# A change to a kernel

A Trainium2 kernel in raw Bass. Each change is traced through the code before it is run; then its result is given, and at the end why.

## The inputs

From the reference program:

~~~python
D_MODEL = 2048
BATCH = 1
SEQ = 256
DEPTH = 1
ATTN_HEAD_DIM = 128
ATTN_HEADS = D_MODEL // ATTN_HEAD_DIM
ATTN_WIDTH = ATTN_HEADS * ATTN_HEAD_DIM
MOBA_BLOCK = 256
MOBA_TOPK = 3
QUERY_CHUNK = 32
SSM_EXPAND = 2
SSM_INNER = SSM_EXPAND * D_MODEL
SSM_HEAD_DIM = 64
SSM_HEADS = SSM_INNER // SSM_HEAD_DIM
SSM_GROUPS = 8
SSM_STATE = 128
SSM_CONV = 4
SSM_CHUNK = 128
SSM_CONV_DIM = SSM_INNER + 2 * SSM_GROUPS * SSM_STATE
N_BRANCHES = 2
D_FF = 4 * D_MODEL
IN_SPLITS = (ATTN_WIDTH, ATTN_WIDTH, ATTN_WIDTH, SSM_INNER, SSM_CONV_DIM, SSM_HEADS, N_BRANCHES * D_MODEL)
IN_COLS = 3 * ATTN_WIDTH + SSM_INNER + SSM_CONV_DIM + SSM_HEADS + N_BRANCHES * D_MODEL
EPS = 1e-6
NEG_INF = -1e30
kernel_name = "hybrid_moba_ssd_gated_block"
_drawn_inputs = setup_inputs
def setup_inputs(seed: int = 0) -> dict:
    key = jax.random.key(seed)
    ks = jax.random.split(key, 18)
    f32 = jnp.float32
    def normal(k, shape, scale):
        return jax.random.normal(k, shape, f32) * scale
    x = normal(ks[0], (BATCH, SEQ, D_MODEL), 1.0)
    mix_norm_w = 1.0 + normal(ks[1], (DEPTH, D_MODEL), 0.02)
    w_in = normal(ks[2], (DEPTH, D_MODEL, IN_COLS), D_MODEL ** -0.5)
    q_norm_w = 1.0 + normal(ks[3], (DEPTH, ATTN_HEAD_DIM), 0.02)
    k_norm_w = 1.0 + normal(ks[4], (DEPTH, ATTN_HEAD_DIM), 0.02)
    conv_w = normal(ks[5], (DEPTH, SSM_CONV, SSM_CONV_DIM), SSM_CONV ** -0.5)
    conv_b = normal(ks[6], (DEPTH, SSM_CONV_DIM), 0.01)
    dt0 = jnp.exp(jax.random.uniform(ks[7], (DEPTH, SSM_HEADS), f32, math.log(1e-3), math.log(1e-1)))
    dt_bias = dt0 + jnp.log(-jnp.expm1(-dt0))
    a_log = jnp.log(jax.random.uniform(ks[8], (DEPTH, SSM_HEADS), f32, 1.0, 16.0))
    d_skip = 1.0 + normal(ks[9], (DEPTH, SSM_HEADS), 0.02)
    ssm_norm_w = 1.0 + normal(ks[10], (DEPTH, SSM_INNER), 0.02)
    w_attn_out = normal(ks[11], (DEPTH, ATTN_WIDTH, D_MODEL), ATTN_WIDTH ** -0.5)
    w_ssm_out = normal(ks[12], (DEPTH, SSM_INNER, D_MODEL), SSM_INNER ** -0.5)
    w_out = normal(ks[13], (DEPTH, D_MODEL, D_MODEL), D_MODEL ** -0.5)
    mlp_norm_w = 1.0 + normal(ks[14], (DEPTH, D_MODEL), 0.02)
    w_up = normal(ks[15], (DEPTH, D_MODEL, D_FF), D_MODEL ** -0.5)
    w_down = normal(ks[16], (DEPTH, D_FF, D_MODEL), D_FF ** -0.5)
    return {"x": x, "mix_norm_w": mix_norm_w, "w_in": w_in, "q_norm_w": q_norm_w, "k_norm_w": k_norm_w,
            "conv_w": conv_w, "conv_b": conv_b, "dt_bias": dt_bias, "a_log": a_log, "d_skip": d_skip,
            "ssm_norm_w": ssm_norm_w, "w_attn_out": w_attn_out, "w_ssm_out": w_ssm_out, "w_out": w_out,
            "mlp_norm_w": mlp_norm_w, "w_up": w_up, "w_down": w_down}
def setup_inputs(seed=0):
    import zlib
    import numpy as np
    out = dict(_drawn_inputs(seed))
    spreads = {}
    factors = {'mix_norm_w': 3.267,
     'q_norm_w': 8.0,
     'k_norm_w': 8.0,
     'conv_b': 7.886,
     'd_skip': 200.0,
     'ssm_norm_w': 16.128,
     'mlp_norm_w': 10.126}
    for name, (base, spread) in spreads.items():
        noise = np.random.default_rng([zlib.crc32(name.encode()), seed]).standard_normal(out[name].shape)
        drawn = base * np.exp(spread * noise) if base else spread * noise
        out[name] = __import__('jax').numpy.asarray(drawn.astype(out[name].dtype))
    for name, factor in factors.items():
        out[name] = (out[name] * factor).astype(out[name].dtype)
    return out
~~~

## The kernel

This version passes the check below. Parts that the changes do not touch are left out, as marked.

~~~python
import concourse.bass as bass
from concourse import mybir
from contextlib import ExitStack
D = 2048
T = 256
P = 128
NTOK = T // P
HD = 128
NH = D // HD
INNER = 2 * D
SHD = 64
SNH = INNER // SHD
# ... lines 13 to 22 left out
COLS = 512
KT = D // P
UK = 2
US = KT // UK
# ... lines 27 to 32 stand in the diff
B_GATE = 40
B_SSM = 44
B_OUT = 52
B_MLP = 56
def build(nc, x, mix_norm_w, w_in, q_norm_w, k_norm_w, conv_w, conv_b, dt_bias, a_log, d_skip, ssm_norm_w,
# ... lines 38 to 48 left out
    with ctx:
        BASE = 16512
        KB = 1024
# ... lines 52 to 55 left out
        raw = [sb(f"raw{s}", "RAW", 4096 * s, [P, UK, COLS]) for s in range(SLOTS)]
        whi = [sb(f"whi{s}", "HI", 4096 * s, [P, UK, COLS], f32r) for s in range(SLOTS)]
        wlo = [sb(f"wlo{s}", "LO", 4096 * s, [P, UK, COLS], f32r) for s in range(SLOTS)]
        xT_hi = sb("xT_hi", "A", 0, [P, KT, T], f32r)
        xT_lo = sb("xT_lo", "A", 16 * KB, [P, KT, T], f32r)
# ... lines 61 to 93 left out
        x_in = sb("x_in", "E", 0, [P, NTOK, D])
# ... lines 95 to 106 left out
        M = sb("M", "W", 0, [P, HG, P])
# ... lines 108 to 170 left out
        rstd2 = small("rstd2", [P, 2])
        assert BASE + at["W"] + woff[0] <= 229344, (woff[0], 229344 - BASE - at["W"])
        dts = [sb(f"dts{i}", "C", 12 * KB + 512 * i, [P, NTOK, SNH]) for i in range(8)]
        xjunk = [sb(f"xjunk{t}", "B", 8 * KB * t, [P, D]) for t in range(NTOK)]
        X_BANK = [6, 7, 4, 5, 2, 3, 6, 7]
        def x_bank(i, kk):
            return 3 if (i, kk) == (0, 1) else X_BANK[i]
        ps = [ctx.enter_context(nc.psum_tensor(f"ps{i}", [P, 512], f32)) for i in range(8)]
        SETS = [(ps[0], ps[1]), (ps[2], ps[3]), (ps[4], ps[5])]
        def sem(name):
            return ctx.enter_context(nc.semaphore(name))
        raw_in = [sem(f"raw_in{s}") for s in range(SLOTS)]
        half_in = sem("half_in")
        half_hi = sem("half_hi")
        half_lo = sem("half_lo")
        hi_ready = sem("hi_ready")
# ... lines 187 to 193 stand in the diff
        blank_ready = sem("blank_ready")
        const_step = sem("const_step")
        const_ready = sem("const_ready")
        mix_loaded = sem("mix_loaded")
        mix_T = sem("mix_T")
        mix_ready = sem("mix_ready")
# ... lines 200 to 206 stand in the diff
        xsq_done = sem("xsq_done")
        xms_done = sem("xms_done")
        rstd1_ready = sem("rstd1_ready")
# ... lines 210 to 330 left out
        def _(sp):
# ... lines 332 to 375 left out
            def x_turn(m, a):
                sp.wait_ge(x_halved, m - 3)
                if m > 4:
                    sp.wait_ge(c_out, m - 4)
                src = x_half_last if m == 11 else x_half
                sp.dma_start_transpose(x_tiles[:, a, :, :], src[:, a, :, :].rearrange("p c t -> p (c t)")) \
                    .then_inc(x_turned, 16)
            def conv_turns(j, s):
                if s in (0, 1) and 2 <= j <= 12:
                    c_turn(j - 2, s)
                if s in (4, 5) and 7 <= j <= 12:
                    x_turn(j - 3, s - 4)
                if s in (2, 3) and j == 13:
                    c_turn(11, s - 2)
                if s in (6, 7) and j == 13:
                    x_turn(10, s - 6)
                if s in (3, 4) and j == 15:
                    x_turn(11, s - 3)
# ... lines 394 to 406 left out
            def load_block(b, w, row0, col0, gate=None, turn=None, conv=None, q=None, k=None, probs=None, m=None, h=None):
                for s in range(SLOTS if isinstance(b, int) and b == 0 else 0, US):
                    sp.wait_ge(lo_ready, US * b + s - SLOTS + 1)
                    src = w[bass.ds(row0 + s * UK * P, UK * P), bass.ds(col0, COLS)]
                    sp.dma_start(raw[s % SLOTS][:, :, :], src.rearrange("(k p) n -> p k n", p=P)) \
                        .then_inc(raw_in[s % SLOTS], 16)
                    if turn is not None and s >= US - 2:
                        r_turn(turn, s - US + 2)
# ... lines 415 to 418 left out
                    if q is not None and s >= US - 2:
                        q_turn(q, s - US + 2)
# ... lines 421 to 429 left out
            for kk in range(UK):
                sp.dma_start(raw[0][:, kk, :], w_in[kk * P:(kk + 1) * P, Q0:Q0 + COLS]) \
                    .then_inc((half_in, raw_in[0])[kk], 16)
            for s in range(1, SLOTS):
                sp.dma_start(raw[s][:, :, :],
                             w_in[s * UK * P:(s + 1) * UK * P, Q0:Q0 + COLS].rearrange("(k p) n -> p k n", p=P)) \
# ... lines 436 to 442 stand in the diff
            sp.wait_ge(dec_exp, 1)
            for c in range(NTOK):
                sp.dma_start(arows[c, :, :, :].rearrange("g h l -> (g h) l"), acumT[0:SNH, c * P:(c + 1) * P]) \
                    .then_inc(arows_stored, 16)
            for g in range(1, 4):
                load_block(B_QKV + 3 * g, w_in, 0, Q0 + g * COLS, k=g - 1, probs={1: 4 * g - 5} if g > 1 else None)
                load_block(B_QKV + 3 * g + 1, w_in, 0, K0 + g * COLS, probs={2: 4 * g - 4, 7: 4 * g - 3})
                load_block(B_QKV + 3 * g + 2, w_in, 0, V0 + g * COLS, q=g, probs={4: 4 * g - 2})
# ... lines 451 to 497 left out
        @block.tensor
        def _(pe):
# ... lines 500 to 531 stand in the diff
                if later(uses):
                    pe.wait_ge(set_free[k], uses)
                for s in range(from_unit, US):
                    if ready:
                        ready(s)
                    pe.wait_ge(hi_ready, US * b + s + 1)
                    pe.wait_ge(lo_ready, US * b + s + 1)
                    sl = s % SLOTS
                    for t in range(NTOK):
                        for kk in range(UK):
                            kt = kt0 + s * UK + kk
                            dst = SETS[k][t][:, :]
                            xh = hi[:, kt, t * P:(t + 1) * P]
                            xl = lo[:, kt, t * P:(t + 1) * P]
                            mm(dst, xh, whi[sl][:, kk, :], start=(s == 0 and kk == 0), stop=False)
                            mm(dst, xh, wlo[sl][:, kk, :], start=False, stop=False)
                            last = mm(dst, xl, whi[sl][:, kk, :], start=False, stop=(s == US - 1 and kk == UK - 1))
                        if first and t == 0 and s == US - 1:
                            last.then_inc(first, 1)
                    last.then_inc(unit_used, 1)
                    for f in (after or {}).get(s, ()):
                        f()
            def keep_clock(n):
                for _ in range(n):
                    mm(ps[1][:, 0:P], blank[:, :], blank[:, :], start=True, stop=True)
            pe.wait_ge(blank_ready, 1)
            keep_clock(4)
# ... lines 559 to 584 stand in the diff
                    if hh == 0:
                        pe.wait_ge(set_free[2], g + 1)
                    if later(n):
                        pe.wait_ge(aT_lo_done, n)
                    mm(ps[7][:, 0:T], v_st[:, 0, hh * HD:(hh + 1) * HD], probT[:, 0:T], start=True, stop=False)
                    mm(ps[7][:, P:T], v_st[:, 1, hh * HD:(hh + 1) * HD], probT[:, T:T + P], start=False,
# ... lines 591 to 603 left out
            def at_scores(n, hh):
                def f():
                    if later(n):
                        pe.wait_ge(biased, n)
                    mm(ps[6][:, 0:T], qT[:, hh, P:T], kT[:, hh, :], start=True, stop=True)
                    mm(ps[6][:, T:T + P], qT[:, hh, 0:P], kT[:, hh, 0:P], start=True, stop=True).then_inc(scores, 1)
                return f
            def par_transposes():
                pe.wait_ge(par_loaded, 16 * 7)
                pe.wait_ge(xT_lo_done, 6)
                nc.tensor.transpose(ps[4][:, 0:CW_C - MLP_C], prow[0:CW_C - MLP_C, 0, :],
                                    ident[0:CW_C - MLP_C, 0:CW_C - MLP_C])
                for i in range(2):
                    last = nc.tensor.transpose(ps[4][:, 128 * (i + 1):128 * (i + 1) + 96], prow[0:96, 1 + i, :],
                                               ident[0:96, 0:96])
                last.then_inc(par_T, 1)
            def dt_matmuls():
                pe.wait_ge(dtw_hi_done, 1)
                pe.wait_ge(dtw_lo_done, 1)
                mm(ps[6][:, 0:T], dtw_hl[:, 0, :], xT_hi[:, 0, :], start=True, stop=False)
                for kt in range(KT):
                    mm(ps[6][0:SNH, 0:T], dtw_hl[:, kt, 0:SNH], xT_lo[:, kt, :], start=False, stop=False)
                for kt in range(1, KT):
                    last = mm(ps[6][:, 0:T], dtw_hl[:, kt, :], xT_hi[:, kt, :], start=False, stop=(kt == KT - 1))
                last.then_inc(dt_mm, 1)
            def dt_transposes():
                pe.wait_ge(dtT_ready, 1)
                for t in range(NTOK):
                    last = transpose(ps[7][:, t * P:(t + 1) * P], dtT[:, t * P:(t + 1) * P])
                last.then_inc(dt_back, 1)
            def decay_matmuls():
                pe.wait_ge(dt_ready, 1)
                pe.wait_ge(mid_ready, 1)
                mm(ps[6][:, 0:SNH], strict[:, :], la[:, 0, :], start=True, stop=True)
                mm(ps[6][:, SNH:2 * SNH], tri[:, :], la[:, 1, :], start=True, stop=True)
                for c in range(NTOK):
                    mm(ps[6][:, (c + 2) * SNH:(c + 3) * SNH], tri_mid[:, :], la[:, c, :], start=True, stop=True)
                for c in range(NTOK):
                    last = mm(ps[6][0:SNH, T + c * P:T + (c + 1) * P], la[:, c, :], tri_mid[:, :], start=True,
# ... lines 643 to 655 stand in the diff
            pe.wait_ge(dec_exp, 1)
            def qkv_group(g):
                a = attention(g - 1)
                stream(B_QKV + 3 * g, 0, g, xT_hi, xT_lo, after=a[0])
                stream(B_QKV + 3 * g + 1, 1, g, xT_hi, xT_lo, after=a[1])
                stream(B_QKV + 3 * g + 2, 2, g, xT_hi, xT_lo, after=a[2])
# ... lines 662 to 665 left out
            stream(B_CONV, 0, 4, xT_hi, xT_lo, after=a[0])
            stream(B_CONV + 1, 1, 4, xT_hi, xT_lo, after=a[1])
            stream(B_CONV + 2, 0, 5, xT_hi, xT_lo, after=a[2])
            stream(B_CONV + 3, 1, 5, xT_hi, xT_lo)
            with pe.Fori(0, 4) as i:
                stream(B_CONV + 4 + 2 * i, 0, 6 + i, xT_hi, xT_lo)
                stream(B_CONV + 5 + 2 * i, 1, 6 + i, xT_hi, xT_lo)
            def ssd_off(n, g):
                def f():
# ... lines 675 to 678 left out
                    mm(ps[7][:, :], cb01[:, :], xd[:, :, :].rearrange("p h d -> p (h d)"), start=True,
                       stop=True).then_inc(off_mm, 1)
                return f
            def ssd_y(n, c, g):
                def f():
# ... lines 684 to 687 left out
                    for hh in range(HG):
                        last = mm(ps[6][:, hh * SHD:(hh + 1) * SHD], M[:, hh, :], xf[:, hh, :], start=True,
                                  stop=True)
                    last.then_inc(y_mm, 1)
                return f
            def ssd_after(n, c, g):
                def seg():
# ... lines 695 to 697 left out
                    mm(ps[6][:, 0:T - c * P], BTg[:, c * P:(c + 1) * P], CTg[:, c * P:T], start=True,
# ... lines 699 to 704 left out
            def ssd_blocks(j):
                b = B_SSD + 4 * j
                stream(b, 0, 10 + 2 * j, xT_hi, xT_lo, after=ssd_after(4 * j, 0, 2 * j))
                stream(b + 1, 1, 10 + 2 * j, xT_hi, xT_lo, after=ssd_after(4 * j + 1, 1, 2 * j))
                stream(b + 2, 0, 11 + 2 * j, xT_hi, xT_lo, after=ssd_after(4 * j + 2, 0, 2 * j + 1))
                stream(b + 3, 1, 11 + 2 * j, aT_hi, aT_lo, after=ssd_after(4 * j + 3, 1, 2 * j + 1))
# ... lines 711 to 713 left out
            with pe.Fori(0, 2) as i:
                for k in range(2):
                    stream(B_GATE + 2 * i + k, k, 18 + i, xT_hi, xT_lo)
            def m_transposes():
                pe.wait_ge(m_ready, 4)
                for c in range(4):
                    for t in range(NTOK):
                        o = (c % 2) * T + t * P
                        last = transpose(ps[4 + c // 2][:, o:o + P], m_st[:, t, c * P:(c + 1) * P])
                last.then_inc(m_T, 1)
            stream(B_SSM, 0, 20, sT_hi, sT_lo, ready=lambda s: pe.wait_ge(sT_lo_done, 2 * s + 2))
            stream(B_SSM + 1, 1, 20, sT_hi, sT_lo, kt0=KT, ready=lambda s: pe.wait_ge(sT_lo_done, KT + 2 * s + 2))
            def ssm_out(j):
                stream(B_SSM + 2 * j, 0, 20 + j, sT_hi, sT_lo)
                stream(B_SSM + 2 * j + 1, 1, 20 + j, sT_hi, sT_lo, kt0=KT)
# ... lines 729 to 731 left out
            def h_transposes(j):
                def f():
# ... lines 734 to 737 left out
                    for c in range(4):
                        for t in range(NTOK):
                            o = (c % 2) * T + t * P
                            last = transpose(ps[ba + c // 2][:, o:o + P],
                                             h[:, t, j * COLS + c * P:j * COLS + (c + 1) * P])
                    last.then_inc(h_T, 1)
# ... lines 744 to 749 left out
            stream(B_OUT, 0, 24, gT_hi, gT_lo, ready=merged_ready, after={2: [m_transposes]})
            for j in range(1, 4):
                stream(B_OUT + j, j % 2, 24 + j // 2, gT_hi, gT_lo, after={2: [h_transposes(2)]} if j == 3 else None)
# ... lines 753 to 757 left out
            def mlp(q):
                b = B_MLP + 8 * q
                for u in range(4):
                    if later(q) or u:
                        stream(b + u, u % 2, 26 + 4 * q + u // 2, hT_hi, hT_lo)
                    else:
                        stream(b, 0, 26, hT_hi, hT_lo, ready=h_ready, after={1: [h_transposes(3)]})
# ... lines 765 to 769 left out
                stream(b + 4, 0, 28 + 4 * q, fT_hi, fT_lo, ready=ff_ready)
                for d in range(1, 4):
                    stream(b + 4 + d, d % 2, 28 + 4 * q + d // 2, fT_hi, fT_lo, first=t0_used if d == 3 else None)
# ... lines 773 to 775 left out
        def _(act):
            A = nc.scalar.activation
            def split(b, s):
                if s >= US:
                    b, s = b + 1, s - US
                act.wait_ge(raw_in[s % SLOTS], 16 * ((US // SLOTS) * b + s // SLOTS + 1))
                if not (isinstance(b, int) and b == 0 and s < SLOTS):
                    act.wait_ge(unit_used, US * b + s - SLOTS + 1)
                A(whi[s % SLOTS][:, :, :], raw[s % SLOTS][:, :, :], ACT.Copy).then_inc(hi_ready, 1)
            def steps(b, work=None, last=False, early=None):
                for s in range(US):
                    for f in (early or {}).get(s, ()):
                        f()
                    if not (last and s + LEAD >= US):
                        split(b, s + LEAD)
                    for f in (work or {}).get(s, ()):
# ... lines 792 to 800 stand in the diff
            act.wait_ge(mix_T, 1)
# ... lines 802 to 826 stand in the diff
            def dtw_round():
                act.wait_ge(dtw_loaded, 16)
                A(dtw_hl[:, :, 0:SNH], dtw[:, :, :], ACT.Copy).then_inc(dtw_hi_done, 1)
# ... lines 830 to 834 left out
            def evac_qk(g, i, st):
                def f():
                    block_done(B_QKV + 3 * g + i)
# ... lines 838 to 841 left out
                    A(st[:, 0, :], SETS[i][0][:, :], ACT.Copy, scale=rstd1[:, 0:1])
                    A(st[:, 1, :], SETS[i][1][:, :], ACT.Copy, scale=rstd1[:, 1:2]).then_inc(set_free[i], 1)
                return f
            def evac_v(g):
                def f():
                    block_done(B_QKV + 3 * g + 2)
                    if later(g):
                        act.wait_ge(pv, 4 * g)
                    A(v_st[:, 0, :], SETS[2][0][:, :], ACT.Copy, scale=rstd1[:, 0:1])
                    A(v_st[:, 1, :], SETS[2][1][:, :], ACT.Copy, scale=rstd1[:, 1:2]).then_inc(set_free[2], 1)
                return f
            def q_halve(g):
                def f():
                    act.wait_ge(qk_normed, 2 * g + 1)
                    if later(g):
                        act.wait_ge(k_turned, 32 * g)
                    A(qk_half[:, :, :, :].rearrange("p a t n -> p a (t n)"),
                      halves(q_st[:, :, :].rearrange("p t n -> p (t n)")), ACT.Copy).then_inc(q_halved, 1)
                return f
            def copy_qT(g):
                def f():
                    act.wait_ge(q_joined, g + 1)
                    act.wait_ge(const_ready, 2)
                    if later(g):
                        act.wait_ge(scores, 4 * g)
                    A(qT[:, :, :], qk_both[:, :, :], ACT.Copy, scale=par[:, QN_C:QN_C + 1]).then_inc(qT_ready, 1)
                return f
            def k_halve(g):
                def f():
                    act.wait_ge(qk_normed, 2 * g + 2)
                    act.wait_ge(q_turned, 32 * g + 32)
                    A(qk_half[:, :, :, :].rearrange("p a t n -> p a (t n)"),
                      halves(k_st[:, :, :].rearrange("p t n -> p (t n)")), ACT.Copy).then_inc(k_halved, 1)
                return f
            def copy_kT(g):
                def f():
                    act.wait_ge(k_joined, g + 1)
                    if later(g):
                        act.wait_ge(scores, 4 * g)
                    A(kT[:, :, :], qk_both[:, :, :], ACT.Copy, scale=par[:, KN_C:KN_C + 1]).then_inc(kT_ready, 1)
# ... lines 882 to 892 left out
                def f():
                    act.wait_ge(normed, 2 * n + 2)
                    if later(n):
                        act.wait_ge(p_turned, 16 * n)
                    A(p_half[:, :, :], halves(prob[:, :]), ACT.Copy).then_inc(p_halved, 1)
                return f
            def at_hi(n):
                def f():
                    act.wait_ge(pv, n + 1)
                    A(aT_hi[:, bass.ds(n, 1), :].rearrange("p a t -> p (a t)"), ps[7][:, 0:T], ACT.Copy) \
                        .then_inc(aT_hi_done, 1)
# ... lines 904 to 935 left out
                A(eac[:, :], ps[6][:, SNH:2 * SNH], ACT.Exp).then_inc(dec_exp, 1)
            def add(d, step, f):
# ... lines 938 to 944 stand in the diff
                a = attention(4 * g - 4)
                add(a[0], 0, copy_kT(g - 1))
                steps(B_QKV + 3 * g, add(a[0], 7, evac_qk(g, 0, q_st)))
                add(a[1], 5, q_halve(g))
                steps(B_QKV + 3 * g + 1, add(a[1], 7, evac_qk(g, 1, k_st)))
                add(a[2], 4, k_halve(g))
                add(a[2], 5, copy_qT(g))
                steps(B_QKV + 3 * g + 2, add(a[2], 7, evac_v(g)))
# ... lines 953 to 955 left out
            def conv_evac(m, k):
                def f():
                    block_done(B_CONV + m)
                    if later(m):
                        act.wait_ge(c_halved, m)
                    A(c_st[:, 0, :], SETS[k][0][:, :], ACT.Copy, scale=rstd1[:, 0:1])
                    A(c_st[:, 1, :], SETS[k][1][:, :], ACT.Copy, scale=rstd1[:, 1:2]).then_inc(set_free[k], 1)
                return f
            def c_halve(m, k, staged):
                def f():
                    act.wait_ge(set_free[k], staged)
                    if later(m):
                        act.wait_ge(c_turned, 32 * m)
                    A(c_half[:, :, :, :].rearrange("p a t n -> p a (t n)"),
                      halves(c_st[:, :, :].rearrange("p t n -> p (t n)")), ACT.Copy).then_inc(c_halved, 1)
# ... lines 971 to 985 left out
                def f():
                    act.wait_ge(c_tap, 12 * m + 12)
                    A(dst, cacc[:, :, :], ACT.Silu).then_inc(c_silu, 1)
# ... lines 989 to 1022 left out
                def f():
                    act.wait_ge(seg_done, n + 1)
                    A(M[:, :, :], M[:, :, :], ACT.Exp).then_inc(dec_done, 1)
                return f
            def z_sigmoid(b, g):
                def f():
# ... lines 1029 to 1032 left out
                    for t in range(NTOK):
                        A(zs[:, t, :], SETS[0][t][:, :], ACT.Sigmoid, scale=rstd1[:, t:t + 1]).then_inc(z_sig, 1)
                return f
            def agate(b, j):
                def f():
                    block_done(b)
                    for t in range(NTOK):
                        i = A(merged[:, t, bass.ds(j * COLS, COLS)], SETS[1][t][:, :], ACT.Sigmoid,
                              scale=rstd1[:, t:t + 1])
                    i.then_inc(set_free[1], 1)
# ... lines 1043 to 1069 left out
            def sgate_evac(b, k, j):
                def f():
                    block_done(b)
                    for t in range(NTOK):
                        i = A(sgate[:, t, bass.ds(j * COLS, COLS)], SETS[k][t][:, :], ACT.Sigmoid,
                              scale=rstd1[:, t:t + 1])
                    i.then_inc(set_free[k], 1)
# ... lines 1077 to 1088 left out
            def s_hi(G):
                def f():
                    act.wait_ge(y_joined, G + 1)
                    for c in range(4):
                        kt = 4 * G + c
                        A(sT_hi[:, kt, :], yT[:, c, :], ACT.Copy,
                          scale=par[:, SSM_C + kt:SSM_C + kt + 1]).then_inc(sT_hi_done, 1)
# ... lines 1096 to 1100 left out
            def half_evac(j):
                def f():
# ... lines 1103 to 1108 left out
                    for t in range(NTOK):
                        i = A(s_half[:, t, :], SETS[0][t][:, :], ACT.Copy)
# ... lines 1111 to 1113 left out
                def f():
                    act.wait_ge(m_ready, j + 1)
                    if later(j):
                        act.wait_ge(m_turned, 32 * j)
                    A(m_half[:, :, :, :].rearrange("p a t n -> p a (t n)"),
                      halves(m_st[:, :, :].rearrange("p t n -> p (t n)")), ACT.Copy).then_inc(m_halved, 1)
                return f
            def g_hi(j):
                def f():
                    act.wait_ge(m_joined, j + 1)
                    A(gT_hi[:, bass.ds(4 * j, 4), :], mT[:, :, :], ACT.Copy).then_inc(gT_hi_done, 1)
# ... lines 1125 to 1138 left out
                def f():
                    act.wait_ge(set_free[j % 2], 25 + j // 2)
                    act.wait_ge(h_sq, 2 * j)
                    for t in range(NTOK):
                        A(zs[:, t, :], h[:, t, j * COLS:(j + 1) * COLS], ACT.Square,
                          accum_out=hss[:, t, j:j + 1]).then_inc(h_sq, 1)
# ... lines 1145 to 1156 left out
            def h_hi_joined(j):
                def f():
                    act.wait_ge(h_joined, j + 1)
                    for c in range(4):
                        kt = 4 * j + c
                        A(hT_hi[:, kt, :], mT[:, c, :], ACT.Copy,
                          scale=par[:, MLP_C + kt:MLP_C + kt + 1]).then_inc(hT_hi_done, 1)
                return f
            def h_hi(j):
                def f():
                    act.wait_ge(h_T, j - 1)
                    ba = 6 if j % 2 == 0 else 4
                    for c in range(4):
                        kt = 4 * j + c
                        A(hT_hi[:, kt, :], ps[ba + c // 2][:, (c % 2) * T:(c % 2 + 1) * T], ACT.Copy,
                          scale=par[:, MLP_C + kt:MLP_C + kt + 1]).then_inc(hT_hi_done, 1)
# ... lines 1173 to 1177 left out
            def relu(b, k, n):
                def f():
# ... lines 1180 to 1184 left out
                    for t in range(NTOK):
                        i = A(r_st[:, t, :], SETS[k][t][:, :], ACT.Relu, scale=rstd2[:, t:t + 1])
# ... lines 1187 to 1189 left out
                def f():
                    act.wait_ge(r_ready, n + 1)
                    if later(n):
                        act.wait_ge(r_turned, 32 * n)
                    A(r_half[:, :, :, :].rearrange("p a t n -> p a (t n)"),
                      halves(r_st[:, :, :].rearrange("p t n -> p (t n)")), ACT.Copy).then_inc(r_halved, 1)
                return f
            def f_hi(n, u):
                def f():
                    act.wait_ge(f_joined, n + 1)
                    A(fT_hi[:, 4 * u:4 * u + 4, :], f_st[:, :, :], ACT.Copy).then_inc(fT_hi_done, 1)
                return f
            def mlp(q, end=False):
# ... lines 1203 to 1212 left out
                for d in range(1, 4):
                    steps(b + 4 + d, last=end and d == 3)
# ... lines 1215 to 1219 left out
        def _(dve):
            V = nc.vector
            def split(b, s):
                if s >= US:
                    b, s = b + 1, s - US
                dve.wait_ge(hi_ready, US * b + s + 1)
                V.tensor_tensor(wlo[s % SLOTS][:, :, :], raw[s % SLOTS][:, :, :], fp(whi[s % SLOTS][:, :, :]),
                                ALU.subtract).then_inc(lo_ready, 1)
            def steps(b, work=None, last=False, early=None):
                for s in range(US):
                    for f in (early or {}).get(s, ()):
                        f()
                    if not (last and s + LEAD >= US):
                        split(b, s + LEAD)
                    for f in (work or {}).get(s, ()):
                        f()
            def block_done(b):
                dve.wait_ge(unit_used, US * b + US)
# ... lines 1238 to 1260 stand in the diff
                    .then_inc(dtw_lo_done, 1)
            def x_mean():
                dve.wait_ge(xsq_done, 2)
# ... lines 1264 to 1315 left out
                def f():
                    n = 2 * g + i
                    dve.wait_ge(qk_rstd, n + 1)
                    v = st[:, :, :].rearrange("p t (h d) -> p (t h) d", d=HD)
                    V.tensor_tensor(v, v, over(rqk[:, :], 2, HD), ALU.mult).then_inc(qk_normed, 1)
# ... lines 1321 to 1377 left out
                def f():
                    dve.wait_ge(aT_hi_done, n + 1)
                    V.tensor_tensor(aT_lo[:, bass.ds(n, 1), :].rearrange("p a t -> p (a t)"), ps[7][:, 0:T],
                                    fp(aT_hi[:, bass.ds(n, 1), :].rearrange("p a t -> p (a t)")),
                                    ALU.subtract).then_inc(aT_lo_done, 1)
# ... lines 1383 to 1392 left out
                    put(5 * hh + 2, at_norm(n0 + hh))
                    put(5 * hh + 8, at_lo(n0 + hh))
                return a
# ... lines 1396 to 1402 stand in the diff
                a = attention(4 * g - 4, g - 1)
                add(a[1], 1, qk_sums(g, 0))
# ... lines 1405 to 1409 left out
                for i in range(3):
                    steps(B_QKV + 3 * g + i, a[i])
# ... lines 1412 to 1483 left out
                def f():
                    dve.wait_ge(cbm_done, n + 1)
                    dve.wait_ge(dec_done, n + 1)
                    V.tensor_tensor(M[:, :, :], M[:, :, :], over(cbm[:, :], 1, HG), ALU.mult) \
                        .then_inc(M_ready, 1)
# ... lines 1489 to 1503 left out
            def z_gate(g):
                def f():
                    for t in range(NTOK):
                        dve.wait_ge(z_sig, 2 * g + 2)
                        i = V.scalar_tensor_tensor(zs[:, t, :], SETS[0][t][:, :], rstd1[:, t:t + 1], zs[:, t, :],
                                                   ALU.mult, ALU.mult)
                    i.then_inc(set_free[0], 1)
                return f
            def y_gated(g, k):
                def f():
                    dve.wait_ge(y_done, g + 1)
                    dve.wait_ge(set_free[0], 11 + g)
                    v = xs[:, bass.ds(g, 1), :, :].rearrange("p a t n -> p (a t) n")
                    V.tensor_tensor(v, v, zs[:, :, :], ALU.mult).then_inc(yz_done, 1)
# ... lines 1518 to 1529 left out
            def merge_attn(b, j):
                def f():
                    block_done(b)
                    dve.wait_ge(set_free[1], 11 + 2 * j)
                    for t in range(NTOK):
                        v = merged[:, t, bass.ds(j * COLS, COLS)]
                        i = V.tensor_tensor(v, v, SETS[1][t][:, :], ALU.mult)
# ... lines 1537 to 1570 left out
            def s_lo(G):
                def f():
                    for c in range(4):
                        kt = 4 * G + c
                        dve.wait_ge(sT_hi_done, kt + 1)
                        V.scalar_tensor_tensor(sT_lo[:, kt, :], yT[:, c, :], par[:, SSM_C + kt:SSM_C + kt + 1],
                                               fp(sT_hi[:, kt, :]), ALU.mult, ALU.subtract).then_inc(sT_lo_done, 1)
# ... lines 1578 to 1606 left out
                def f():
                    dve.wait_ge(gT_hi_done, j + 1)
                    V.tensor_tensor(gT_lo[:, bass.ds(4 * j, 4), :], mT[:, :, :], fp(gT_hi[:, bass.ds(4 * j, 4), :]),
                                    ALU.subtract).then_inc(gT_lo_done, 1)
# ... lines 1611 to 1641 left out
            def h_lo_joined(j):
                def f():
                    for c in range(4):
                        kt = 4 * j + c
                        dve.wait_ge(hT_hi_done, H_DONE[j] + c + 1)
                        V.scalar_tensor_tensor(hT_lo[:, kt, :], mT[:, c, :], par[:, MLP_C + kt:MLP_C + kt + 1],
                                               fp(hT_hi[:, kt, :]), ALU.mult, ALU.subtract).then_inc(hT_lo_done, 1)
                return f
            def h_lo(j):
                def f():
                    ba = 6 if j % 2 == 0 else 4
                    for half in range(2):
                        dve.wait_ge(hT_hi_done, H_DONE[j] + 2 * half + 2)
                        for cc in range(2):
                            kt = 4 * j + 2 * half + cc
                            V.scalar_tensor_tensor(hT_lo[:, kt, :], ps[ba + half][:, cc * T:(cc + 1) * T],
                                                   par[:, MLP_C + kt:MLP_C + kt + 1], fp(hT_hi[:, kt, :]),
# ... lines 1659 to 1670 left out
                def f():
                    dve.wait_ge(set_free[1], 28 + 4 * q)
                    V.tensor_tensor(r_st[:, :, :], r_st[:, :, :], r_st[:, :, :], ALU.mult).then_inc(r_ready, 1)
# ... lines 1674 to 1685 left out
                def f():
                    dve.wait_ge(fT_hi_done, n + 1)
                    V.tensor_tensor(fT_lo[:, 4 * u:4 * u + 4, :], f_st[:, :, :], fp(fT_hi[:, 4 * u:4 * u + 4, :]),
                                    ALU.subtract).then_inc(fT_lo_done, 1)
                return f
            def h_down(q, d, last=False):
                def f():
                    if last:
                        dve.wait_ge(t0_used, 4)
                        v = h[:, 0, d * COLS:(d + 1) * COLS]
                        V.tensor_tensor(v, v, SETS[d % 2][0][:, :], ALU.add).then_inc(last_tile0, 1)
                        block_done(B_MLP + 8 * q + 4 + d)
                        v = h[:, 1, d * COLS:d * COLS + T]
                        V.tensor_tensor(v, v, SETS[d % 2][1][:, 0:T], ALU.add).then_inc(last_tile1, 1)
                        v = h[:, 1, d * COLS + T:(d + 1) * COLS]
                        V.tensor_tensor(v, v, SETS[d % 2][1][:, T:2 * T], ALU.add).then_inc(set_free[d % 2], 1)
                        return
                    block_done(B_MLP + 8 * q + 4 + d)
                    for t in range(NTOK):
                        v = h[:, t, d * COLS:(d + 1) * COLS]
                        i = V.tensor_tensor(v, v, SETS[d % 2][t][:, :], ALU.add)
                    i.then_inc(set_free[d % 2], 1)
                return f
            def mlp(q, end=False):
# ... lines 1710 to 1719 left out
                for d in range(1, 4):
                    steps(b + 4 + d, {7: [h_down(q, d, end and d == 3)]}, last=end and d == 3)
# ... lines 1722 to 1726 left out
        def _(pool):
            G = nc.gpsimd
# ... lines 1729 to 1752 left out
            def load_params():
# ... lines 1754 to 1759 left out
                for i in range(2):
                    pool.dma_start(prow[0:96, 1 + i, :],
                                  conv_w[0, 2 * i:2 * i + 2, :].rearrange("k (a b) -> (k a) b", b=P)) \
# ... lines 1763 to 1768 stand in the diff
            G.tensor_tensor(rstd1[:, :], xss[:, :], neghalf[:, 0:2], ALU.pow).then_inc(rstd1_ready, 1)
            pool.wait_ge(par_ready, 1)
            G.tensor_scalar(par[:, QN_C:QN_C + 1], par[:, QN_C:QN_C + 1], HD ** -0.5, None, ALU.mult) \
# ... lines 1772 to 1864 left out
~~~

## The check

Each version is built for the chip and then run in the instruction-level simulator with its race detector on. The run must end, and the outputs must be finite and agree with the reference within bounds. A version can fail by a data race, a semaphore race, a deadlock, NaN or inf, wrong values, a read of memory that it has not written, or a refusal by the build. The simulator fills memory that was never written with NaN and refuses most reads of bytes that still belong to an earlier tile.

## Change 1, to the kernel above

~~~diff
--- before.py
+++ after.py
@@ -27,6 +27,7 @@
 SLOTS = 4
 LEAD = 3
 XLEAD = 2
+HIGH_FIRST = 4
 B_QKV = 0
 B_CONV = 12
 B_SSD = 24
@@ -187,7 +188,7 @@
         lo_ready = sem("lo_ready")
         unit_used = sem("unit_used")
         set_free = [sem(f"set_free{k}") for k in range(3)]
-        x_loaded = [sem(f"x_loaded{c}") for c in range(5)]
+        x_loaded = [sem(f"x_loaded{c}") for c in range(4)]
         par_loaded = sem("par_loaded")
         row_loaded = sem("row_loaded")
         dtw_loaded = sem("dtw_loaded")
@@ -200,7 +201,6 @@
         par_T = sem("par_T")
         par_ready = sem("par_ready")
         x_first = sem("x_first")
-        x_T_first = sem("x_T_first")
         x_T = sem("x_T")
         xT_hi_done = sem("xT_hi_done")
         xT_lo_done = sem("xT_lo_done")
@@ -436,7 +436,7 @@
                     .then_inc(raw_in[s], 16)
                 sp.dma_start(x_in[:, :, s * COLS:(s + 1) * COLS],
                              x[:, s * COLS:(s + 1) * COLS].rearrange("(t p) n -> p t n", p=P)) \
-                    .then_inc(x_loaded[s + 1], 16)
+                    .then_inc(x_loaded[s], 16)
             load_block(B_QKV, w_in, 0, Q0)
             load_block(B_QKV + 1, w_in, 0, K0)
             load_block(B_QKV + 2, w_in, 0, V0, q=0)
@@ -500,32 +500,32 @@
             mm = nc.tensor.matmul
             def transpose(dst, src):
                 return nc.tensor.transpose(dst, src, ident[:, :])
-            def first_unit(hi, lo, between):
+            def first_unit(hi, lo):
                 for kk in range(UK):
-                    pe.wait_ge(xT_lo_done, kk + 1)
+                    pe.wait_ge(xT_hi_done, kk + 1)
                     pe.wait_ge((half_hi, hi_ready)[kk], 1)
                     for t in range(NTOK):
                         mm(SETS[0][t][:, :], hi[:, kk, t * P:(t + 1) * P], whi[0][:, kk, :], start=(kk == 0), stop=False)
+                    pe.wait_ge(xT_lo_done, kk + 1)
+                    for t in range(NTOK):
                         mm(SETS[0][t][:, :], lo[:, kk, t * P:(t + 1) * P], whi[0][:, kk, :], start=False, stop=False)
-                    if kk == 0:
-                        between()
                     pe.wait_ge((half_lo, lo_ready)[kk], 1)
                     for t in range(NTOK):
                         last = mm(SETS[0][t][:, :], hi[:, kk, t * P:(t + 1) * P], wlo[0][:, kk, :], start=False,
                                   stop=False)
                 last.then_inc(unit_used, 1)
-            def second_unit(hi, lo):
-                pe.wait_ge(xT_lo_done, 4)
-                pe.wait_ge(hi_ready, 2)
+            def unit_high_first(s, hi, lo):
+                pe.wait_ge(xT_lo_done, 2 * s + 2)
+                pe.wait_ge(hi_ready, s + 1)
                 for t in range(NTOK):
                     for kk in range(UK):
                         for part in (hi, lo):
-                            mm(SETS[0][t][:, :], part[:, UK + kk, t * P:(t + 1) * P], whi[1][:, kk, :], start=False,
+                            mm(SETS[0][t][:, :], part[:, s * UK + kk, t * P:(t + 1) * P], whi[s][:, kk, :], start=False,
                                stop=False)
-                pe.wait_ge(lo_ready, 2)
+                pe.wait_ge(lo_ready, s + 1)
                 for t in range(NTOK):
                     for kk in range(UK):
-                        last = mm(SETS[0][t][:, :], hi[:, UK + kk, t * P:(t + 1) * P], wlo[1][:, kk, :], start=False,
+                        last = mm(SETS[0][t][:, :], hi[:, s * UK + kk, t * P:(t + 1) * P], wlo[s][:, kk, :], start=False,
                                   stop=False)
                 last.then_inc(unit_used, 1)
             def stream(b, k, uses, hi, lo, kt0=0, ready=None, after=None, first=None, from_unit=0):
@@ -559,26 +559,30 @@
             pe.wait_ge(const_ready, 1)
             pe.wait_ge(mix_loaded, 16)
             nc.tensor.transpose(ps[0][:, 0:KT], prow[0:KT, 3, :], ident[0:KT, 0:KT]).then_inc(mix_T, 1)
+            def x_turn(i, kk, t):
+                kt = 2 * i + kk
+                return transpose(ps[x_bank(i, kk)][:, kk * T + t * P:kk * T + (t + 1) * P],
+                                 x_in[:, t, kt * P:(kt + 1) * P])
             def x_transposes(i):
                 def f():
-                    if i:
-                        pe.wait_ge(x_loaded[i if i < 2 else i // 2 + 1], 16)
+                    pe.wait_ge(x_loaded[i // 2], 16)
                     if i >= 5:
                         pe.wait_ge(xT_lo_done, 2 * max(i - 5, 1))
                     for kk in range(2):
-                        if i == 0:
-                            pe.wait_ge((x_first, x_loaded[0])[kk], 16)
                         for t in range(NTOK):
-                            kt = 2 * i + kk
-                            last = transpose(ps[x_bank(i, kk)][:, kk * T + t * P:kk * T + (t + 1) * P],
-                                             x_in[:, t, kt * P:(kt + 1) * P])
-                        if i == 0 and kk == 0:
-                            last.then_inc(x_T_first, 1)
-                            keep_clock(3)
+                            last = x_turn(i, kk, t)
                     last.then_inc(x_T, 1)
                 return f
-            x_transposes(0)()
-            keep_clock(1)
+            keep_clock(2)
+            for t in range(NTOK):
+                pe.wait_ge((x_first, x_loaded[0])[t], 16)
+                for i in range(2):
+                    for kk in range(2):
+                        last = x_turn(i, kk, t)
+                    if t:
+                        last.then_inc(x_T, 1)
+                if t == 0:
+                    keep_clock(4)
             def at_pv(n, hh, g):
                 def f():
                     pe.wait_ge(probT_ready, n + 1)
@@ -643,13 +647,14 @@
                               stop=True)
                 last.then_inc(dec_mm, 1)
             pe.wait_ge(mix_ready, 1)
-            first_unit(xT_hi, xT_lo, x_transposes(1))
-            x_transposes(XLEAD)()
-            second_unit(xT_hi, xT_lo)
-            x_transposes(XLEAD + 1)()
-            a = {s: [x_transposes(XLEAD + s)] for s in range(2, US - XLEAD)}
+            first_unit(xT_hi, xT_lo)
+            for s in range(1, HIGH_FIRST):
+                x_transposes(XLEAD + s - 1)()
+                unit_high_first(s, xT_hi, xT_lo)
+            x_transposes(XLEAD + HIGH_FIRST - 1)()
+            a = {s: [x_transposes(XLEAD + s)] for s in range(HIGH_FIRST, US - XLEAD)}
             a[6] = [par_transposes]
-            stream(B_QKV, 0, 0, xT_hi, xT_lo, ready=lambda s: pe.wait_ge(xT_lo_done, 2 * s + 2), after=a, from_unit=2)
+            stream(B_QKV, 0, 0, xT_hi, xT_lo, ready=lambda s: pe.wait_ge(xT_lo_done, 2 * s + 2), after=a, from_unit=HIGH_FIRST)
             stream(B_QKV + 1, 1, 0, xT_hi, xT_lo, after={0: [dt_matmuls], 1: [dt_transposes]})
             pe.wait_ge(par_ready, 1)
             stream(B_QKV + 2, 2, 0, xT_hi, xT_lo, after={1: [decay_matmuls]})
@@ -792,9 +797,8 @@
                         f()
             def block_done(b):
                 act.wait_ge(unit_used, US * b + US)
-            for c0, n, landed in ((0, P, x_first), (P, P, x_loaded[0]), (T, T, x_loaded[1])):
-                act.dma_start(x_in[:, :, c0:c0 + n],
-                              x[:, c0:c0 + n].rearrange("(t p) n -> p t n", p=P)).then_inc(landed, 16)
+            for t in range(NTOK):
+                act.dma_start(x_in[:, t, 0:COLS], x[t * P:(t + 1) * P, 0:COLS]).then_inc((x_first, x_loaded[0])[t], 16)
             act.wait_ge(const_ready, 1)
             act.wait_ge(const_ready, 1)
             A(gss[:, :], ident[:, 0:2], ACT.Copy)
@@ -802,25 +806,22 @@
             A(par[:, 0:KT], ps[0][:, 0:KT], ACT.Copy).then_inc(mix_ready, 1)
             act.wait_ge(mix_ready, 1)
             def x_hi(i):
-                def f(kks=(0, 1)):
-                    if i or 1 in kks:
-                        act.wait_ge(x_T, i + 1)
-                    else:
-                        act.wait_ge(x_T_first, 1)
-                    for kk in kks:
+                def f():
+                    act.wait_ge(x_T, i + 1)
+                    for kk in range(2):
                         kt = 2 * i + kk
                         A(xT_hi[:, kt, :], ps[x_bank(i, kk)][:, kk * T:(kk + 1) * T], ACT.Copy,
                           scale=par[:, MIX_C + kt:MIX_C + kt + 1]).then_inc(xT_hi_done, 1)
                 return f
-            x_hi(0)((0,))
             act.wait_ge(half_in, 16)
             A(whi[0][:, 0, :], raw[0][:, 0, :], ACT.Copy).then_inc(half_hi, 1)
-            x_hi(0)((1,))
+            x_hi(0)()
             act.wait_ge(raw_in[0], 16)
             A(whi[0][:, 1, :], raw[0][:, 1, :], ACT.Copy).then_inc(hi_ready, 1)
             x_hi(1)()
-            for i in range(1, LEAD):
-                split(0, i)
+            x_hi(2)()
+            act.wait_ge(hi_ready, 2)
+            split(0, 2)
             def x_squares():
                 for t in range(NTOK):
                     A(xjunk[t][:, :], x_in[:, t, :], ACT.Square, accum_out=xss[:, t:t + 1]).then_inc(xsq_done, 1)
@@ -938,7 +939,7 @@
                 d.setdefault(step, []).append(f)
                 return d
             w = {5: [dtw_round], 6: [x_squares], 7: [par_copy, evac_qk(0, 0, q_st)]}
-            steps(B_QKV, w, early={s: [x_hi(XLEAD + s)] for s in range(US - XLEAD)})
+            steps(B_QKV, w, early={s: [x_hi(XLEAD + s)] for s in range(1, US - XLEAD)})
             steps(B_QKV + 1, {1: [dtT_copy], 2: [dt_chain], 6: [q_halve(0)], 7: [evac_qk(0, 1, k_st)]})
             steps(B_QKV + 2, {1: [dec_chain], 4: [k_halve(0)], 5: [copy_qT(0)], 7: [evac_v(0)]})
             def qkv_group(g):
@@ -1238,23 +1239,23 @@
             V.memset(blank[:, :], 0.0).then_inc(blank_ready, 1)
             dve.wait_ge(mix_ready, 1)
             def x_lo(i):
-                def f(kks=(0, 1)):
-                    for kk in kks:
+                def f():
+                    for kk in range(2):
                         kt = 2 * i + kk
-                        dve.wait_ge(xT_hi_done, 2 * i + 2 if i else kk + 1)
+                        dve.wait_ge(xT_hi_done, 2 * i + kk + 1)
                         V.scalar_tensor_tensor(xT_lo[:, kt, :], ps[x_bank(i, kk)][:, kk * T:(kk + 1) * T],
                                                par[:, MIX_C + kt:MIX_C + kt + 1], fp(xT_hi[:, kt, :]), ALU.mult,
                                                ALU.subtract).then_inc(xT_lo_done, 1)
                 return f
-            x_lo(0)((0,))
             dve.wait_ge(half_hi, 1)
             V.tensor_tensor(wlo[0][:, 0, :], raw[0][:, 0, :], fp(whi[0][:, 0, :]), ALU.subtract).then_inc(half_lo, 1)
-            x_lo(0)((1,))
+            x_lo(0)()
             dve.wait_ge(hi_ready, 1)
             V.tensor_tensor(wlo[0][:, 1, :], raw[0][:, 1, :], fp(whi[0][:, 1, :]), ALU.subtract).then_inc(lo_ready, 1)
             x_lo(1)()
-            for i in range(1, LEAD):
-                split(0, i)
+            split(0, 1)
+            x_lo(2)()
+            split(0, 2)
             def dtw_rest():
                 dve.wait_ge(dtw_hi_done, 1)
                 V.tensor_tensor(dtw_hl[:, :, SNH:2 * SNH], dtw[:, :, :], fp(dtw_hl[:, :, 0:SNH]), ALU.subtract) \
@@ -1396,7 +1397,7 @@
             def add(d, step, f):
                 d.setdefault(step, []).append(f)
                 return d
-            steps(B_QKV, {5: [dtw_rest], 6: [x_mean]}, early={s: [x_lo(XLEAD + s)] for s in range(US - XLEAD)})
+            steps(B_QKV, {5: [dtw_rest], 6: [x_mean]}, early={s: [x_lo(XLEAD + s)] for s in range(1, US - XLEAD)})
             steps(B_QKV + 1, {2: [dt_chain], 4: [qk_sums(0, 0)], 5: [qk_norm(0, 0, q_st)]})
             steps(B_QKV + 2, {1: [qk_sums(0, 1)], 2: [dec_chain], 3: [qk_norm(0, 1, k_st), q_join(0)], 7: [k_join(0)]})
             def qkv_group(g):
@@ -1763,6 +1764,9 @@
                         .then_inc(par_loaded, 16)
                 for w, dst in ((dt_bias, dbias), (a_log, alog), (d_skip, dskip)):
                     pool.dma_start(dst[:, :], w[0].partition_broadcast(P)).then_inc(row_loaded, 16)
+            pool.wait_ge(raw_in[1], 16)
+            pool.wait_ge(hi_ready, 1)
+            G.tensor_copy(whi[1][:, :, :], raw[1][:, :, :]).then_inc(hi_ready, 1)
             pool.wait_ge(x_T, 5)
             load_params()
             pool.wait_ge(xms_done, 1)
~~~

### Trace

**Step 1. The hunks in order.**
- New constant `HIGH_FIRST = 4`.
- `x_loaded` shrinks from 5 semaphores to 4; `x_T_first` is removed.
- SP: the `x_in` column blocks s = 1..3 now raise `x_loaded[s]`.
- PE: `first_unit` waits on `xT_hi_done`, then on `xT_lo_done`; `second_unit` becomes `unit_high_first(s)` on `whi[s]`, `wlo[s]`.
- PE: `x_turn` helper; `x_transposes` waits on `x_loaded[i // 2]`; transposes i = 0, 1 run up front, per token tile, into `ps[6]`, `ps[3]`, `ps[7]`; `keep_clock` into `ps[1]`.
- PE: units 1..3 run high-first; `stream` starts at `from_unit=4`.
- ACT: two DMAs `x_in[:, t, 0:COLS]` raise `x_first` and `x_loaded[0]`.
- ACT: `x_hi` takes both kk; `split(0, 1)` goes; `x_hi(2)`, a wait `hi_ready >= 2` and `split(0, 2)` come; `early` starts at s = 1.
- DVE: the `x_lo` wait becomes `xT_hi_done >= 2*i + kk + 1`; new order of `x_lo` and `split`; `early` starts at s = 1.
- Pool: a new `tensor_copy` from `raw[1]` to `whi[1]`, raising `hi_ready`.

**Step 2. Loads of x.** KT = 16, US = 8, COLS = 512. ACT loads columns 0:512 for t = 0 (`x_first`) and t = 1 (`x_loaded[0]`). Transposes i = 0, 1 read kt 0..3, columns 0..511, each behind `pe.wait_ge((x_first, x_loaded[0])[t], 16)`. For i = 2, 3 the columns are 512..1023 and the wait is `x_loaded[1]`, raised by SP at s = 1. For i = 4, 5 it is `x_loaded[2]`, columns 1024..1535; for i = 6, 7 `x_loaded[3]`, columns 1536..2047. Each semaphore has one DMA and each index is below 4.

**Step 3. Count of `x_T`.** In the opening loop t = 0 increments nothing. At t = 1 the last transpose of i = 0 gives 1 and that of i = 1 gives 2. The Trainium skill, "PSUM — Partial Sum Buffer", states that matmuls start and complete in program order, so value 1 covers the t = 0 transposes too. Then s = 1, 2, 3 call `x_transposes(2)`, `(3)`, `(4)`; `x_transposes(XLEAD + HIGH_FIRST - 1)` is i = 5; `a` holds s = 4, 5, giving i = 6, 7. The total is 8, in order, matching `act.wait_ge(x_T, i + 1)`. ACT and DVE each run i = 0, 1, 2 directly and i = 3..7 through `early`, so both done counters reach 16.

**Step 4. `hi_ready` with two producers.** Can ACT and Pool increments change places? ACT's copy of `whi[0][:, 1, :]` gives 1. Pool waits `hi_ready >= 1` and `raw_in[1] >= 16`, then gives 2. ACT's `act.wait_ge(hi_ready, 2)` stands before `split(0, 2)`, which gives 3. At that wait only Pool can supply the second increment, so the values keep their meaning: `steps` at s = 0 runs `split(0, 3)` for 4. DVE's `split(0, 1)` waits for 2 and PE's `unit_high_first(1)` waits for 2 before reading `whi[1]`. The next write of `whi[1]` is ACT's `split(0, 5)` behind `unit_used >= 2`. SP reloads `raw[1]` at s = 5 behind `lo_ready >= 2`, which follows Pool's completion through DVE's wait. Both operands lie in SBUF, which GpSimd can reach. Whether the builder accepts an `f32r` output on GpSimd, the Trainium skill does not say; that point stays open.

**Step 5. PSUM banks read by `x_hi` and `x_lo`.** `X_BANK = [6, 7, 4, 5, 2, 3, 6, 7]`, with `x_bank(0, 1) = 3`. Only i = 0 splits its two halves over two banks. The old wait was `2 * i + 2 if i else kk + 1`: for i ≥ 1 DVE started only after both ACT copies out of the bank. The new wait is `2 * i + kk + 1`.
- i = 0: kk = 0 waits for 1 and reads `ps[6][:, 0:256]`, while ACT's second copy reads `ps[3][:, 256:512]`. Different banks.
- i = 1: ACT's third copy reads `ps[7][:, 0:256]` and raises the count to 3; its fourth reads `ps[7][:, 256:512]`. DVE at kk = 0 waits `xT_hi_done >= 3` and reads `ps[7][:, 0:256]`.

Is DVE's read ordered with ACT's fourth copy? DVE's earlier waits are `mix_ready`, `half_hi >= 1`, `xT_hi_done >= 2`, `hi_ready >= 1`. All of these come from ACT instructions ahead of `x_hi(1)`. ACT does not wait on `xT_lo_done` between its two copies. Nothing orders the pair, and both cover all 128 partitions of bank 7. The same skill page states that two engines on one bank and quadrant at once raise a collision error, a ScalarE read against a VectorE read included, and at disjoint columns too. This is an unordered PSUM bank conflict.
- i = 2: bank 4, DVE waits for 5 while ACT's sixth copy reads columns 256:512. DVE's prior `split(0, 1)` waits only on Pool's increment, so the conflict repeats.
- i = 7: bank 7, DVE waits for 15 and ACT's sixteenth copy is still free to run. DVE's last `split` before it waits `hi_ready >= 8`, from ACT's `split(0, 7)`, which precedes `x_hi(7)`. Unordered again.

**Step 6. PE writes against those readers.** `x_hi(0)` reads banks 6 and 3 after `x_T >= 1`, while PE still writes i = 1 into bank 7; no bank is shared. Reuse: i = 5 writes bank 3 behind `xT_lo_done >= 2`; i = 6 writes bank 6 behind `>= 2`; i = 7 writes bank 7 behind `>= 4`. Each value covers DVE's reads, and DVE's kk = 1 read follows ACT's second copy. `first_unit` writes `ps[0]` after `pe.wait_ge(mix_ready, 1)`, which covers ACT's read of `ps[0][:, 0:KT]`. It writes `ps[1]` after the `keep_clock` matmuls on the same queue, opening with `start=(kk == 0)`.

**Step 7. Units and progress.** `first_unit` reads `hi[:, kk]` behind `xT_hi_done >= kk + 1` and `lo[:, kk]` behind `xT_lo_done >= kk + 1`. Units s = 1, 2, 3 read kt 2..7 behind `xT_lo_done >= 4, 6, 8`, `hi_ready` and `lo_ready >= 2, 3, 4`, slots 1..3. `unit_used` reaches 4 before `stream` begins at s = 4. Is there a cycle? ACT's `x_hi(2)` needs `x_T >= 3`, after `first_unit`, whose needs all precede it. Unit 1 needs Pool and DVE's `x_lo(1)` and `split(0, 1)`. Unit 2 needs `split(0, 2)`, after `x_hi(2)`. Unit 3 needs `x_lo(3)` at step 1, after `split(0, 3)`, which has no `unit_used` wait since s < SLOTS. Pool's new lines precede its `x_T >= 5` wait; Pool's earlier lines are left out. The printed waits form no cycle.

**Step 8. Weighing.** The loads, the `x_T` count, the two-producer `hi_ready` and the slot reuse close on quoted waits. The `f32r` copy on GpSimd is an open possibility of refusal at build, with no printed line to support it. The lowered wait in `x_lo` leaves DVE and ACT unordered on one PSUM bank for every i from 1 to 7, first on `ps[7]` at i = 1, and the missing order holds on every schedule. The forecast is failure by a PSUM bank conflict reported as a data race.

Verdict before the run: it fails with a data race (chance of passing: 10 in 100).

### Result

The version failed with a data race.

~~~text
PsumBankConflict: PSUM bank conflict (core 0): DVE READ(ps7) and the earlier Activation READ(ps7) both use PSUM bank 7, partitions 0-31, and nothing orders them: the earlier instruction is Activation instruction #10 and engine DVE is only synchronized with Activation instructions through #9.
Prior Instruction I-10434 : ACT Activation out=[dt.float32r@xT_hi_61_set+768:[[4096, 128], [1, 256]]] in=[dt.float32@ps7_set+256:[[512, 128], [1, 256]], 0, dt.float32@par_140_set+3:[[306, 128], [1, 1]], 0] func=ActivationFunctionType.Copy  update:S[xT_hi_done]++1
Current Instruction I-13375 : DVE TensorScalarPtr wait:S[xT_hi_done]>=3 out=[dt.float32r@xT_lo_62_set+512:[[4096, 128], [1, 256]]] in=[dt.float32@ps7_set:[[512, 128], [1, 256]], dt.float32@par_140_set+2:[[306, 128], [1, 1]], dt.float32@xT_hi_61_set+512:[[4096, 128], [1, 256]]] op0=AluOpType.mult reverse0=False op1=AluOpType.subtract reverse1=False apply_transpose=False is_tensor_scalar_addr=False is_scalar_tensor_tensor=True is_tensor_tensor_scan=False negate_second_output=False  update:S[xT_lo_done]++1
~~~

## Trying a fix

Step 5 found this fault. I-13375 is DVE's `x_lo(1)` at kk = 0, waiting for `xT_hi_done` >= 3; I-10434 is ACT's instruction #10, the kk = 1 copy, while DVE is synchronized only through #9. Restoring the shared-bank count of `2 * i + 2` supplies the order.

~~~diff
--- before.py
+++ after.py
@@ -1243,5 +1243,5 @@
                     for kk in range(2):
                         kt = 2 * i + kk
-                        dve.wait_ge(xT_hi_done, 2 * i + kk + 1)
+                        dve.wait_ge(xT_hi_done, 2 * i + 2 if i else kk + 1)
                         V.scalar_tensor_tensor(xT_lo[:, kt, :], ps[x_bank(i, kk)][:, kk * T:(kk + 1) * T],
                                                par[:, MIX_C + kt:MIX_C + kt + 1], fp(xT_hi[:, kt, :]), ALU.mult,
~~~

For every i from 1 to 7, DVE now starts only after both ACT copies out of the bank; i = 0 keeps its finer waits because its halves lie in banks 6 and 3. ACT never needs `x_lo(i)` to finish `x_hi(i)`, so no cycle appears. What remains is a fault hidden behind the first: the Pool copy with its `f32r` output, or left-out Pool lines. Everything else printed closes, so a pass is likely. Chance of passing: 88 in 100.

The patched version passed the check.

The pass confirms that the old count cures the conflict, with no second fault hidden behind it in the simulator; the patched version was not run on a chip. The `f32r` copy on Pool built and ran as well. The patch gives up VectorE's start between the two ScalarE copies for i = 1 to 7. The other place to mend is `x_bank`, where halves in separate banks would keep that start if the waits that guard each bank's reuse were worked out again.

## Why change 1 failed

The rule comes from the message and agrees with the Trainium skill, "PSUM — Partial Sum Buffer": two engines may not access one bank and quadrant at once, even two readers at disjoint columns. Before the change the wait `2 * i + 2 if i else kk + 1` protected these lines. A chip would be harmed whenever the reads overlap: that page reports a collision error and mostly wrong data for colliding readers.

The trace in hindsight. Step 5 decided it, and it holds: it named the bank, the wait value and ScalarE's fourth copy. The open doubt of step 4 is settled for the build and the simulator: the patched version keeps `G.tensor_copy(whi[1][:, :, :], raw[1][:, :, :])` with its `f32r` output and passes; on a chip this is not run. The repeats of the conflict for i = 2 to 7 follow from the code and are not reported by the message; the patched version does not have them, since it restores `2 * i + 2`. Step 7 rested partly on left-out GpSimd lines and said so.

To carry over. When a change lowers the count at which VectorE starts reading PSUM behind ScalarE, work out for every loop index which bank and quadrant ScalarE's still-uncovered reads touch. Disjoint columns of one bank do not separate two readers in one quadrant; either the reads are ordered or they use another bank or another quadrant.
